# A change to a kernel

A Trainium2 kernel in raw Bass. Each change is traced through the code before it is run; then its result is given, and at the end why.

## The inputs

From the reference program:

~~~python
D_MODEL = 1024
BATCH = 1
SEQ = 256
DEPTH = 2
ROPE_THETA = 500000.0
EPS = 1e-6
NEG = -1e30
Q_BLOCK = 128
GROUP_WIDTH = D_MODEL // 4
D_MIX = 4 * GROUP_WIDTH
MLA_HEADS = 4
MLA_NOPE = 64
MLA_ROPE = 32
MLA_QK = MLA_NOPE + MLA_ROPE
MLA_V = GROUP_WIDTH // MLA_HEADS
MLA_Q_RANK = 256
MLA_KV_RANK = 128
CONV_WIDTH = 3
SG_CHUNK = 128
SG_GROUPS = 4
SG_GDIM = GROUP_WIDTH // SG_GROUPS
MOBA_HEADS = 4
MOBA_HD = GROUP_WIDTH // MOBA_HEADS
MOBA_ROT = MOBA_HD // 4
MOBA_BLOCK = 256
MOBA_TOPK = 3
SPLIT_SIZES = (
    MLA_Q_RANK, MLA_KV_RANK, MLA_ROPE, GROUP_WIDTH,
    GROUP_WIDTH, GROUP_WIDTH, GROUP_WIDTH, GROUP_WIDTH,
    GROUP_WIDTH, GROUP_WIDTH, GROUP_WIDTH,
    GROUP_WIDTH, GROUP_WIDTH, GROUP_WIDTH, GROUP_WIDTH,
)
D_IN = 3488
GRID_W = 64
N_HEADS = 16
HEAD_DIM = D_MODEL // N_HEADS
NA_ROWS = 8
NA_COLS = 16
NA_QCOLS = NA_COLS
NA_KCOLS = 2 * NA_COLS
GQA_KV_HEADS = 4
GQA_GROUP = N_HEADS // GQA_KV_HEADS
ROPE_THETA_2 = 10000.0
N_GROUPS = 4
TOP_K = 2
def setup_inputs(seed=0):
    out = dict(first_inputs(seed))
    for name, value in second_inputs(seed + 1).items():
        if name != "x":
            out[name + "_2"] = value
    return out
def setup_inputs(seed=0):
    import zlib
    import numpy as np
    out = dict(_drawn_inputs(seed))
    spreads = {}
    factors = {'mla_q_norm_g': 5.778,
     'mla_kv_norm_g': 4.991,
     'mla_q_g': 7.83,
     'mla_k_nope_g': 6.844,
     'mla_k_rope_g': 8.0,
     'sg_ln_g': 3.03,
     'sg_ln_b': 4.871,
     'moba_q_g': 7.915,
     'moba_k_g': 8.0,
     'ada_b_2': 4.471,
     'na_rpb_2': 7.134,
     'gqa_q_norm_2': 31.033,
     'gqa_k_norm_2': 29.135,
     'moe_b_group_2': 4.688,
     'moe_b_expert_2': 8.0}
    for name, (base, spread) in spreads.items():
        noise = np.random.default_rng([zlib.crc32(name.encode()), seed]).standard_normal(out[name].shape)
        drawn = base * np.exp(spread * noise) if base else spread * noise
        out[name] = __import__('jax').numpy.asarray(drawn.astype(out[name].dtype))
    for name, factor in factors.items():
        out[name] = (out[name] * factor).astype(out[name].dtype)
    return out
~~~

## The kernel

This version passes the check below. Parts that the changes do not touch are left out, as marked.

~~~python
from contextlib import ExitStack
import numpy as np
import concourse.bass as bass
from concourse import mybir
F32 = mybir.dt.float32
I32 = mybir.dt.int32
ALU = mybir.AluOpType
ACT = mybir.ActivationFunctionType
AX = mybir.AxisListType.X
P = 128
NT = 2
D = 1024
NC = 8
DEPTH = 2
EPS = 1e-6
LN_EPS = 1e-5
ALPHA = float((2 * DEPTH) ** 0.25)
NEG = -1e30
TWO_PI = 6.283185307179586
C1 = 6.28125
C2 = float(np.float32(round((TWO_PI - C1) * 2 ** 21) / 2 ** 21))
C3 = float(np.float32(TWO_PI - C1 - C2))
MAGIC = 12582912.0
CQ, CKV, KR, GA, CH, CB, CC, GB, SU, SV, GC, MQ, MK, MV, GD = (
    0, 256, 384, 416, 672, 928, 1184, 1440, 1696, 1952, 2208, 2464, 2720, 2976, 3232)
D_IN = 3488
R_QG, R_KN, R_KR, R_CW, R_LG, R_LB, R_DQ, R_DK, R_END = 0, 96, 160, 192, 960, 1216, 1472, 1536, 1600
K_ID, K_S1, K_S2, K_X1, K_X2, K_TRI, K_INV, K_DESC, K_COS, K_SIN, K_UP, K_SEL, K_IOTA, K_END = (
    0, 128, 256, 384, 512, 640, 896, 920, 928, 992, 1056, 1184, 1312, 1344)
RING = 5
EXTRA = 3
ORDER = (0, 2, 1, 3)
NE = 32
CAP = 32
A_BIG, A_XN, A_HT, A_YT, A_WA, A_SS, A_EE, A_ET, A_ROWS, A_UQ, A_UKV, A_SGW, A_CBC, A_END = (
    0, 6976, 9024, 11072, 13120, 15168, 17216, 19264, 21312, 22912, 23680, 24192, 24704, 24960)
LOOSE = "loose"
class Queue:
    def __init__(self, sem, serial):
        self.sem, self.serial, self.ops, self.n, self.seen = sem, serial, [], 0, {}
    def waits(self, after):
        out = []
        for t in after:
            for s, v in (t if isinstance(t, list) else [t]):
                if self.seen.get(s.name, 0) < v:
                    self.seen[s.name] = v
                    out.append((s, v))
        return out
    def now(self):
        return (self.sem, self.n)
    def do(self, fn, *after):
        w = self.waits([t for t in after if t is not LOOSE])
        if self.serial and self.n and LOOSE not in after:
            w += self.waits([(self.sem, self.n)])
        self.n += 1
        self.ops.append((w, fn, self.sem, 1))
        return (self.sem, self.n)
    def quiet(self, fn, *after):
        self.ops.append((self.waits(after), fn, None, 0))
    def dma(self, fn, sem, *after):
        self.ops.append((self.waits(after), fn, sem, 16))
    def wait(self, *after):
        self.ops.append((self.waits(after), None, None, 0))
    def branch(self, count, over, body, other, *after):
        self.ops.append((self.waits(after), None, None, 0))
        self.ops.append((count, over, body, other, None))
    def emit(self, eng):
        run(eng, self.ops)
# ... lines 69 to 85 left out
def program(nc, A, out):
    with ExitStack() as ctx:
        def sb(name, shape, dt=F32):
            return ctx.enter_context(nc.sbuf_tensor(name, shape, dt))
        def sem(name):
            return ctx.enter_context(nc.semaphore(name))
        ring = sb("ring", [P, RING, 4096])
        AR = sb("AR", [P, A_END])
        X = sb("X", [P, NT, D])
# ... lines 95 to 112 left out
        ones = sb("ones", [P, 128])
        st = sb("st", [P, 64])
        st2 = sb("st2", [P, 64])
        sm = sb("sm", [P, 2, 16])
        gates = sb("gates", [P, NT, NE])
        over = sb("over", [P, NT, NE])
        cnt = sb("cnt", [P, NE + 1], I32)
        def view(o, *dims):
            n = 1
            for d in dims:
                n *= d
            v = AR[:, o:o + n]
            if len(dims) == 2:
                v = v.rearrange("p (a b) -> p a b", a=dims[0])
            if len(dims) == 3:
                v = v.rearrange("p (a b c) -> p a b c", a=dims[0], b=dims[1])
            return v
        BIG = view(A_BIG, NT, D_IN)
        XN = view(A_XN, NT, D)
        HT = view(A_HT, NC, 256)
        YT = view(A_YT, NC, 256)
        WA = view(A_WA, 2048)
        SSF = view(A_SS, 2048)
        SS = [view(A_SS + 1024 * u, 4, 256) for u in range(2)]
        EE = [view(A_EE + 1024 * u, 4, 256) for u in range(2)]
        ET = [view(A_ET + 1024 * u, 8, 128) for u in range(2)]
# ... lines 139 to 143 left out
        LNG = view(A_WA, 2, D)
        JUNK = view(A_EE, D)
        GB_ = view(A_EE + 1024, D)
        TMP = view(A_ET, 512)
        banks = [ctx.enter_context(nc.psum_tensor(f"bk{i}", [P, 512], F32)) for i in range(8)]
        V = Queue(sem("s_v"), True)
        S = Queue(sem("s_s"), True)
        G = Queue(sem("s_g"), True)
        PE = Queue(sem("s_pe"), False)
        SP = Queue(sem("s_sp"), False)
# ... lines 154 to 161 left out
        s_out = sem("s_out")
        free = [[] for _ in range(8)]
# ... lines 164 to 167 left out
        n_pieces = [len(slots)]
        def piece(src, c, n, among=RING, first=None):
            s = min(range(among), key=lambda i: slot_age[i])
            slot_age[s] = n_pieces[0] if first is None else first
            n_pieces[0] += first is None
            dst = slots[s][:, 0:c * n].rearrange("p (c n) -> p c n", c=c)
            SP.dma(lambda e: e.dma_start(dst, src), slot_sem[s], slot_rel[s])
            slot_rel[s] = None
            slot_n[s] += 16
            return dst, (slot_sem[s], slot_n[s]), s
        def kxn(w, j0, n):
            return w[:, j0:j0 + n].rearrange("(p c) n -> p c n", p=P)
        def tt(q, o, a, b, op, *after):
            return q.do(lambda e: e.tensor_tensor(o, a, b, op), *after)
        def ts(q, o, a, s1, op0, s2, op1, *after):
            if s2 is None:
                return q.do(lambda e: e.tensor_scalar(o, a, s1, None, op0), *after)
            return q.do(lambda e: e.tensor_scalar(o, a, s1, s2, op0, op1), *after)
        def stt(o, a, s, b, op0, op1, *after):
            return V.do(lambda e: e.scalar_tensor_tensor(out=o, in0=a, scalar=s, in1=b, op0=op0, op1=op1), *after)
        def red(o, a, op, *after):
            return V.do(lambda e: e.tensor_reduce(o, a, AX, op), *after)
        def recip(o, a, *after):
            return V.do(lambda e: e.reciprocal(o, a), *after)
        def vcopy(o, a, *after):
            return V.do(lambda e: e.tensor_copy(o, a), *after)
        def act(o, a, f, *after, **kw):
            return S.do(lambda e: e.activation(o, a, f, **kw), *after)
        def mm(o, l, r, start, stop, *after):
            PE.quiet(lambda e: e.matmul(o, l, r, start=start, stop=stop), *after)
        def mml(o, l, r, start, stop, *after):
            return PE.do(lambda e: e.matmul(o, l, r, start=start, stop=stop), *after)
        ident = cst[:, K_ID:K_ID + 128]
        def tr(o, a, *after):
            k = a.shape[0]
            PE.quiet(lambda e: e.transpose(o, a, ident[0:k, 0:k]), *after)
        def trl(o, a, *after):
            k = a.shape[0]
            return PE.do(lambda e: e.transpose(o, a, ident[0:k, 0:k]), *after)
        def bcast(a, ax, n):
            u = a.unsqueeze(ax)
            sh = list(u.shape)
            sh[ax] = n
            return u.to_broadcast(sh)
        evac_turn = [0]
        def evac(o, a, *after, scale=None, on_v=None):
            evac_turn[0] ^= 1
            if evac_turn[0] if on_v is None else on_v:
                if scale is None:
                    return vcopy(o, a, LOOSE, *after)
                return ts(V, o, a, scale, ALU.mult, None, None, LOOSE, *after)
            if scale is None:
                return act(o, a, ACT.Copy, LOOSE, *after)
            return act(o, a, ACT.Copy, LOOSE, *after, scale=scale)
        def rsqrt(o, a, *after):
            n = a.shape[1]
            return G.do(lambda e: e.tensor_tensor(o, a, half[:, 0:n], ALU.pow), *after)
        def small(dst, src, s, *after):
            G.dma(lambda e: e.dma_start(dst, src), s, *after)
        SP.dma(lambda e: e.dma_start(cst[:, 0:K_S1], A["cst"][:, 0:K_S1]), s_x)
# ... lines 228 to 232 left out
        def layer_loads(l, *after):
            small(rows[:, :], A["rows"][l:l + 1, :].to_broadcast([P, R_END]), s_lay[l], *after)
            small(wuq, A["mla_w_uq"][l].rearrange("(p c) n -> p c n", p=P), s_lay[l])
            small(wukv, A["mla_w_ukv"][l], s_lay[l])
            small(sgw, A["sg_w"][l], s_lay[l])
            return (s_lay[l], 64)
# ... lines 239 to 259 left out
            def reduce_angle(dst, shift):
                ts(V, rk, ang, 1.0 / TWO_PI, ALU.mult, shift, ALU.add)
                ts(V, rk, rk, MAGIC, ALU.add, None, None)
                ts(V, rk, rk, MAGIC, ALU.subtract, None, None)
                stt(dst, rk, -C1, ang, ALU.mult, ALU.add)
                stt(dst, rk, -C2, dst, ALU.mult, ALU.add)
                return stt(dst, rk, -C3, dst, ALU.mult, ALU.add)
            def clamp_pi(dst):
                return ts(V, dst, dst, 3.1415925, ALU.min, -3.1415925, ALU.max)
# ... lines 269 to 275 left out
        fillers = []
        unread = [None]
        fill_banks = [[7]]
        def fill_bank():
            b = fill_banks[0].pop(0)
            fill_banks[0].append(b)
            return b
        def flush():
            f, unread[0] = unread[0], None
            if f:
                f()
        def fill(k=1):
            for _ in range(k):
                if fillers:
                    flush()
                    fillers.pop(0)()
        def fill_all():
            fill(len(fillers))
            flush()
        def to_cols(dst, src, fix, t_src, after_dst):
            out_t = []
            sv = [src[:, t, :].rearrange("p (k c) -> p c k", c=NC) for t in range(NT)]
# ... lines 298 to 311 left out
            return out_t
        def attend(groups, per=0):
            n = len(groups)
            t_qk, t_ex, t_rc = [None] * n, [None] * n, [None] * n
# ... lines 316 to 397 left out
                def scaled():
                    e = tt(V, g["out"].rearrange("p (a b) d -> p b a d", b=2),
                           bk[:, 0:256].rearrange("p (b a d) -> p b a d", b=2, a=2),
                           bcast(sm[:, u, 12:16].rearrange("p (b a) -> p b a", b=2), 3, 64), ALU.mult, tk, t_rc[j], LOOSE)
                    free[6] = [e]
                    done.append(e)
# ... lines 404 to 418 left out
            return done
        def ada(i):
            sel = cst[:, K_SEL:K_SEL + 128]
            def step(j):
                k, hf = divmod(j, 2)
                b = fill_bank()
                bk = banks[b]
                w, t_w, s = piece(kxn(A["ada_w"][i], 512 * j, 512), NC, 512)
                for c in range(NC):
                    q = c % 4
                    args = (bk[32 * q:32 * q + 32, :], cbc[:, c, :], w[:, c, :], c < 4, c >= 4)
                    if c == NC - 1:
                        tk = mml(*args)
                    else:
                        mm(*args, t_w, t_cb, free[b])
                slot_rel[s] = [tk]
                unread[0] = lambda: read(k, hf, b, tk)
            def read(k, hf, b, tk):
                bk = banks[b]
                e = act(mpart[:, :], bk[:, :], ACT.Copy, LOOSE, tk, mp_free[0])
                if k in (2, 5):
                    r = 32 * (2 * i + k // 3)
                    tk = mml(bk[:, :], sel, mpart[:, :], True, True, e)
                    o = grow[r:r + 1, 512 * hf:512 * hf + 512]
                    e = stt(o, bk[r:r + 1, :], 1.0, o, ALU.add, ALU.add, tk, t_small2, LOOSE)
                else:
                    rv = mpart[:, :].rearrange("p (k c) -> p c k", c=8)
                    ph = slice(64 * hf, 64 * hf + 64)
                    for c in range(8):
                        args = (bk[ph, c:c + 1], rv[:, c, :], sel[:, 0:1], True, True)
                        if c == 7:
                            tk = mml(*args)
                        else:
                            mm(*args, e)
                    e = stt(mod[ph, i, 8 * k:8 * k + 8], bk[ph, 0:8], 1.0 if k in (1, 4) else 0.0,
                            abc[ph, i, 8 * k:8 * k + 8], ALU.add, ALU.add, tk, t_small2, LOOSE)
                mp_free[0] = [tk]
                free[b] = [e]
                t_mod[i] = e
            return [lambda j=j: step(j) for j in range(12)]
        mp_free = [[]]
        t_mod = [None, None]
        def sect(o, n):
            return BIG[:, :, o:o + n]
        def plain(o, a, c, *after):
            return evac(o, a, *after, on_v=c // 2 % 2)
        def first_layer(l, t_x, t_lay):
            def fix(o, a, c, *after):
                return evac(o, a, *after, scale=ng[:, l, c:c + 1], on_v=c // 2 % 2)
# ... lines 468 to 471 left out
            t_rs = rsqrt(st2[:, 48:50], st[:, 32:34], t_b, t_half)
            def chunk(j0, n, t, w, t_w, b):
                for c in range(NC):
                    args = (banks[b][:, 0:n], HT[:, c, t * 128:(t + 1) * 128], w[:, c, :], c == 0, c == NC - 1)
                    if c == NC - 1:
                        return mml(*args)
                    mm(*args, t_w, t_h, free[b])
# ... lines 479 to 482 left out
            t_w_in = {}
            def segment(j0, n, name):
                got = []
                def step(t):
                    if not t:
                        got.append(piece(kxn(A["w_in"][l], j0, n), NC, n))
                    w, t_w, s = got[0]
                    b = fill_bank()
                    tk = chunk(j0, n, t, w, t_w, b)
                    if t:
                        slot_rel[s] = [tk]
                    unread[0] = lambda: read(t, b, tk)
                def read(t, b, tk):
                    e = act(BIG[:, t, j0:j0 + n], banks[b][:, 0:n], ACT.Copy, LOOSE, tk, t_rs, scale=st2[:, 48 + t:49 + t])
                    free[b] = [e]
                    t_w_in[name] = e
                    seen[name] = seen.get(name, 0) + 1
                return [lambda: step(0), lambda: step(1)]
            seen = {}
            def need(name):
                while seen.get(name, 0) < 2:
                    if fillers:
                        fill()
                    else:
                        flush()
                return t_w_in[name]
            Y = view(A_HT, NT, D)
# ... lines 510 to 512 left out
            zj = [a.rearrange("p (t n) -> p t n", t=NT) for a in zj] + [sect(CC, 256)]
            def gates_and_norm():
                t_all = [need(name) for name in ("v", "a", "b", "g", "s")]
                t_g.extend(act(sect(o, 256), sect(o, 256), ACT.Silu, t_all, LOOSE) for o in (GB, GC, GA, GD))
# ... lines 517 to 532 left out
                t_pre["g"] = tt(G, sect(GC, 256), sect(GC, 256), sect(SU, 256), ALU.mult)
            def conv():
                sh = [cst[:, K_S2:K_S2 + 128], cst[:, K_S1:K_S1 + 128], ident]
                xs = [cst[:, K_X2:K_X2 + 128], cst[:, K_X1:K_X1 + 128]]
# ... lines 537 to 547 left out
                def read():
                    e = tt(V, Y[:, :, 256:512], sect(GB, 256), banks[b][:, :].rearrange("p (t n) -> p t n", t=NT), ALU.mult,
                           tk, t_pre["g"], PE.now(), LOOSE)
                    free[b] = [e]
                unread[0] = read
            def spatial():
                b = fill_bank()
                for t in range(NT):
# ... lines 556 to 562 left out
                def read():
                    m = sect(SU, 256)
                    for t in range(NT):
                        e = tt(V, m[:, t, :].rearrange("p (g d) -> p g d", g=4),
                               banks[b][:, 256 * t:256 * t + 256].rearrange("p (g d) -> p g d", g=4),
                               bcast(sgb[:, l, :], 2, 64), ALU.add, tk, t_pre["g"], t_small2, LOOSE)
                    free[b] = [e]
                    done_y.append(tt(V, Y[:, :, 512:768], sect(GC, 256), m, ALU.mult, e, LOOSE))
# ... lines 571 to 578 left out
            for t in range(NT):
                tk = chunk(CQ, 416, t, w, t_w, 4 + t)
                e = evac(BIG[:, t, CQ:CQ + 416], banks[4 + t][:, 0:416], tk, t_rs, scale=st2[:, 48 + t:49 + t], on_v=t)
                free[4 + t] = [e]
                t_p.append(e)
            slot_rel[s] = [tk]
            if l == 0:
                SP.wait(t_small, t_lay)
            fill_banks[0] = [7, 6]
            assert not fillers
            fillers.extend(segment(MQ, 512, "qk") + segment(MV, 512, "v"))
            others = segment(GA, 512, "a") + segment(CB, 512, "b") + segment(GB, 512, "g") + segment(SV, 512, "s")
            mods = ada(l)
            for i in range(8):
                fillers.append(others[i])
                if i % 2:
                    fillers.append(mods.pop(0))
            rest = gates_and_norm, mods.pop(0), conv, mods.pop(0), spatial
            fillers.extend([*rest, *mods])
            fill()
            S3 = st[:, 0:6].rearrange("p (t n) -> p t n", t=NT)
            for t in range(NT):
                for o, n, k in ((0, 256, 0), (256, 128, 1), (384, 32, 2)):
                    t_sq = act(WA[:, 512 * t + o:512 * t + o + n], BIG[:, t, o:o + n], ACT.Square, t_p, t_x, LOOSE,
                               scale=float(np.float32(n) ** np.float32(-0.5)), accum_out=S3[:, t, k:k + 1])
            t_b = ts(V, st[:, 0:6], st[:, 0:6], EPS, ALU.add, None, None, t_sq)
            t_r = rsqrt(st2[:, 0:6], st[:, 0:6], t_b)
            R3 = st2[:, 0:6].rearrange("p (t n) -> p t n", t=NT)
            def rn(k, n):
                return R3[:, :, k:k + 1].to_broadcast([P, NT, n])
            def rowb(o, n):
                return bcast(rows[:, o:o + n], 1, NT)
# ... lines 611 to 633 left out
            QF = SSF[:, 1280:2048].rearrange("p (t n) -> p t n", t=NT)
            KV = YT[:, 0:4, :].rearrange("p a n -> p (a n)").rearrange("p (t n) -> p t n", t=NT)
# ... lines 636 to 668 left out
            KA = YT[:, 4:7, :].rearrange("p a n -> p (a n)").rearrange("p (t h d) -> p t h d", t=NT, h=4)
# ... lines 670 to 700 left out
            QAT = XN[0:96, 0, :].rearrange("p (h n) -> p h n", h=4)
            KAT = XN[0:96, 1, :].rearrange("p (h n) -> p h n", h=4)
# ... lines 703 to 725 left out
            x8 = [BIG[:, t, MQ:MQ + 512].rearrange("p (h d) -> p h d", h=8) for t in range(NT)]
            V.wait(t_r)
            for t in range(NT):
                tt(V, x8[t], x8[t], bcast(R12[:, t, :], 2, 64), ALU.mult, LOOSE)
# ... lines 730 to 737 left out
            QD = [WA[:, 256 * i:256 * i + 256] for i in range(2)]
            KD = [WA[:, 512 + 256 * i:768 + 256 * i] for i in range(2)]
# ... lines 740 to 767 left out
            V.wait(t_ma)
            S.wait(t_ma)
            fill_banks[0] = [7]
            t_o = attend(groups, 2)
            fill_banks[0] = [7, 6]
            while not done_y:
                if fillers:
                    fill()
                else:
                    flush()
            tt(V, Y[:, :, 0:256], sect(GA, 256), sect(CQ, 256), ALU.mult, t_g, LOOSE, t_o)
            t_y = [tt(V, Y[:, :, 768:1024], sect(GD, 256), sect(MQ, 256), ALU.mult, LOOSE), *done_y]
            fill()
# ... lines 781 to 798 left out
        t_x = t_in
# ... lines 800 to 803 left out
        def modulated(i, k, t_src):
            return to_cols(HT, X, lambda o, a, c, *after: modulate(i, k, o, a, c, c // 2 % 2, *after), t_src, [PE.now()])
        def modulate(i, k, o, a, c, on_v, *after):
            sc, sh = mod[:, i, 8 * (k + 1) + c:8 * (k + 1) + c + 1], mod[:, i, 8 * k + c:8 * k + c + 1]
            if on_v:
                return ts(V, o, a, sc, ALU.mult, sh, ALU.add, LOOSE, *after, t_mod[i])
            return act(o, a, ACT.Identity, LOOSE, *after, t_mod[i], bias=sh, scale=sc)
        def norm_rows(i, k, *after):
            s = s_row[2 * i + k]
            small(LNG[:, 0, :], A["ln_g"][i, k:k + 1, :].to_broadcast([P, D]), s, *after)
            small(LNG[:, 1, :], A["ln_b"][i, k:k + 1, :].to_broadcast([P, D]), s)
            return (s, 32)
        LNC = cst[:, K_S1:K_S1 + 64].rearrange("p (w n c) -> p w n c", w=2, n=4)
        COMB = cst[:, K_S1 + 64:K_S1 + 112].rearrange("p (n w c) -> p n w c", n=3, w=2)
        def norm_columns():
            for w, name in enumerate(("ln_g", "ln_b")):
                small(LNC[:, w], A[name].rearrange("i k (p c) -> p (i k) c", c=NC), s_lnc, PE.now())
            for n, (i, k) in enumerate(((0, 3), (1, 0), (1, 3))):
                sc, sh = mod[:, i, 8 * (k + 1):8 * (k + 1) + 8], mod[:, i, 8 * k:8 * k + 8]
                tt(V, COMB[:, n, 0], LNC[:, 0, n], sc, ALU.mult, (s_lnc, 32), t_mod)
                tt(V, COMB[:, n, 1], LNC[:, 1, n], sc, ALU.mult)
                t_comb[0] = tt(V, COMB[:, n, 1], COMB[:, n, 1], sh, ALU.add)
        t_comb = [None]
        bn_s = st[:, 0:24].rearrange("p (t c n) -> p t c n", t=NT, c=2)
        bn_a = st[:, 24:28].rearrange("p (t n) -> p t n", t=NT)
        def stats(t, c, src, *after):
            return V.do(lambda e: e.bn_stats(bn_s[:, t, c, :], src[:, t, 512 * c:512 * c + 512]), *after)
        def normed(t, src):
            V.do(lambda e: e.bn_aggr(bn_a[:, t, :], bn_s[:, t].rearrange("p c n -> p (c n)")))
            t_b = ts(V, st[:, 28 + t:29 + t], bn_a[:, t, 1:2], LN_EPS, ALU.add, None, None)
            t_r = rsqrt(st2[:, t:t + 1], st[:, 28 + t:29 + t], t_b)
            return ts(V, X[:, t, :], src[:, t, :], bn_a[:, t, 0:1], ALU.subtract, st2[:, t:t + 1], ALU.mult, t_r, LOOSE)
        def norm_cols(n, t, t_n):
            out_t = []
            xv = X[:, t, :].rearrange("p (k c) -> p c k", c=NC)
            old = [PE.now()]
            for h in range(2):
                b = 2 * t + h
                for a in range(4):
                    o = banks[b][:, 128 * a:128 * a + 128]
                    if a == 3:
                        tk = trl(o, xv[:, 4 * h + a, :])
                    else:
                        tr(o, xv[:, 4 * h + a, :], t_n, free[b])
                for a in range(4):
                    c = 4 * h + a
                    o, x = HT[:, c, 128 * t:128 * t + 128], banks[b][:, 128 * a:128 * a + 128]
                    sc, sh = COMB[:, n, 0, c:c + 1], COMB[:, n, 1, c:c + 1]
                    if t and h:
                        e = ts(V, o, x, sc, ALU.mult, sh, ALU.add, LOOSE, tk, old, t_comb[0])
                    else:
                        e = act(o, x, ACT.Identity, LOOSE, tk, old, t_comb[0], bias=sh, scale=sc)
                free[b] = [e]
                out_t.append(e)
            return out_t
        def finish(t_lr, *after):
            t_n = [tt(G, X[:, t, :], X[:, t, :], LNG[:, 0, :], ALU.mult, t_lr, *after, LOOSE) for t in range(NT)]
            t_n = [tt(G, X[:, t, :], X[:, t, :], LNG[:, 1, :], ALU.add, t_n[t], LOOSE) for t in range(NT)]
            return t_n[-1]
        def gate_rows(i, k, half_, bank, *after):
            r = 32 * (2 * i + k)
            return mml(banks[bank][:, :], ones[r:r + 1, :], grow[r:r + 1, 512 * half_:512 * half_ + 512], True, True,
                       free[bank], t_mod[i], t_half, *after)
# ... lines 867 to 902 left out
        BF = view(A_BIG, NT * D_IN)
        def neighbourhood(t_h):
            QT = BF[:, 0:2048].rearrange("p (b n) -> p b n", b=8)
            KT = BF[:, 2048:4096].rearrange("p (b n) -> p b n", b=8)
            VV = BF[:, 4096:6144].rearrange("p (t n) -> p t n", t=NT)
            BB = view(A_WA, 2, 1024)
# ... lines 909 to 962 left out
        def gqa(t_h, t_fin):
            QKV = BF[:, 0:3072].rearrange("p (t n) -> p t n", t=NT)
            QT = BF[:, 3072:5120].rearrange("p (b n) -> p b n", b=8)
            KT = BF[:, 5120:6144].rearrange("p (b n) -> p b n", b=4)
            KDUP = view(A_SS + 1024, NT * 4, 128).rearrange("p (t j) (u d) -> p t j u d", t=NT, u=2)
            GT = [[view(6144 + 256 * w + 128 * f, NT * 2 * 2, 16).rearrange("p (t a o) d -> p t a o d", t=NT, a=2)
# ... lines 969 to 976 left out
            t_k = []
            def columns(j, t_x):
                for t in range(NT):
                    b = 2 * (j % 2) + t
                    for i in range(4):
                        o = banks[b][:, i * 128:(i + 1) * 128]
                        a = QKV[:, t, 512 * j + 128 * i:512 * j + 128 * i + 128] if j < 2 else \
                            KDUP[:, t, i].rearrange("p u d -> p (u d)")
                        if i == 3:
                            tk = trl(o, a)
                        else:
                            tr(o, a, t_x, free[b])
                    dst = QT[:, 4 * j:4 * j + 4, t * 128:(t + 1) * 128] if j < 2 else KT[:, :, t * 128:(t + 1) * 128]
                    e = evac(dst, banks[b][:, :].rearrange("p (b n) -> p b n", b=4), tk, on_v=t)
                    free[b] = [e]
                    t_k.append(e)
            t_x, t_values = [], []
            for j in range(3):
# ... lines 995 to 1009 left out
                        free[b] = [e]
                        t_q.append(e)
                slot_rel[s] = [tk]
                if j:
                    columns(j - 1, t_x)
                nh = 8 if j < 2 else 4
                x = QKV[:, :, 512 * j:512 * j + 64 * nh].rearrange("p t (h d) -> p t h d", d=64)
                sq = view(A_SS, NT * nh, 64)
                t_v = V.now()
                t_a = [act(sq[:, nh * t:nh * t + nh, :], x[:, t], ACT.Square, t_q[t], t_v, LOOSE) for t in range(NT)]
                ss = [st[:, nh * t:nh * t + nh] for t in range(NT)]
                sr = [st2[:, nh * t:nh * t + nh] for t in range(NT)]
                t_r = []
                for t in range(NT):
# ... lines 1024 to 1042 left out
                for x1, x2, m in turns:
                    tt(V, x1, m[0], m[1], ALU.subtract, LOOSE)
                    t_x = tt(V, x2, m[2], m[3], ALU.add, LOOSE)
            V.wait(t_x)
            for t in range(NT):
                t_x = vcopy(KDUP[:, t], bcast(x[:, t], 2, 2), LOOSE)
            columns(2, t_x)
            for b, t, tk in t_values:
                e = act(QKV[:, t, 1280:1536], banks[b][:, 0:256], ACT.Copy, LOOSE, tk)
# ... lines 1052 to 1062 left out
        ACC = view(A_SS, NT, D)
        SEL = [view(A_EE + 1024 * t, NE, CAP) for t in range(NT)]
        XG = [view(A_ET + 1024 * u, NC, 128) for u in range(2)]
        YS = view(A_ROWS, D)
        GS = [view(A_ROWS + 1024 + 256 * u, NT, 128) for u in range(2)]
        GST = [view(A_ROWS + 1536 + 256 * u, 256) for u in range(2)]
        AT = [view(A_ROWS + 2048 + 512 * u, 4, 128) for u in range(2)]
        AA = [view(A_ROWS + 3072 + 128 * u, 128) for u in range(2)]
        SG = [view(A_ROWS + 3328 + 128 * u, 128) for u in range(2)]
        def router(i, t_h):
            RT = view(A_SS, 1024)
            def rt(o, *dims):
                return view(A_SS + o, *dims)
            bk = banks[4]
# ... lines 1077 to 1087 left out
            L = rt(0, NT, 36)
# ... lines 1089 to 1092 left out
            def first_max(lv, n, m, oh):
                tmp = rt(72, NT, n)
                red(m, lv, ALU.max)
                tt(V, tmp, lv, bcast(m, 2, n), ALU.is_equal)
                tt(V, tmp, tmp, bcast(desc[:, 8 - n:8], 1, NT), ALU.mult)
                red(rt(88, NT), tmp, ALU.max)
                return tt(V, oh, tmp, bcast(rt(88, NT), 2, n), ALU.is_equal)
# ... lines 1100 to 1111 left out
            asg = rt(256, NT, 32)
            t_as = tt(V, asg.rearrange("p t (g e) -> p t g e", g=4), bcast(ohg, 3, 8), bcast(both, 2, 4), ALU.mult)
            t_d = tt(V, eg, lg, bcast(mg, 2, 4), ALU.subtract, LOOSE)
            t_e = act(eg, eg, ACT.Exp, t_d)
            up = cst[:, K_UP:K_UP + 128]
            bk = banks[5]
            mm(bk[:, 0:32], up, asg[:, 0, :], True, True, t_as, free[5], t_half)
            mm(bk[:, 32:64], up, asg[:, 1, :], True, False)
            mm(bk[:, 32:64], ones[:, :], asg[:, 0, :], False, True)
            mm(bk[:, 64:96], ones[:, :], asg[:, 0, :], True, False)
            t_po = mml(bk[:, 64:96], ones[:, :], asg[:, 1, :], False, True)
            t_d = tt(V, rt(90, NT), m2, m1, ALU.subtract)
            e2 = rt(90, NT)
            t_e2 = act(e2, e2, ACT.Exp, t_d)
            zg, z2 = rt(320, NT), rt(322, NT)
            red(zg, eg, ALU.add, t_e)
            ts(V, z2, e2, 1.0, ALU.add, None, None, t_e2)
            tt(V, zg, zg, z2, ALU.mult)
            recip(zg, zg)
            tt(V, oh2, oh2, bcast(e2, 2, 8), ALU.mult)
            tt(V, oh1, oh1, oh2, ALU.add)
            tt(V, oh1, oh1, bcast(zg, 2, 8), ALU.mult)
            pm = rt(324, NT, 32)
            stt(pm, bk[:, 0:64].rearrange("p (t e) -> p t e", t=NT), 1.0, asg, ALU.add, ALU.mult, t_po)
            t_pm = ts(V, pm, pm, -1.0, ALU.add, None, None)
            t_sel = []
            for e0, ne in ((0, 4), (4, NE - 4)):
                for t in range(NT):
                    tk = tt(V, SEL[t][:, e0:e0 + ne, :], bcast(cst[:, K_IOTA:K_IOTA + CAP], 1, ne),
                            bcast(pm[:, t, e0:e0 + ne], 2, CAP), ALU.is_equal, t_pm, LOOSE)
                t_sel.append(tk)
            for t in range(NT):
                t_ga = tt(V, gates[:, t, :].rearrange("p (g e) -> p g e", g=4), bcast(ohg[:, t, :], 2, 8),
                          bcast(oh1[:, t, :], 1, 4), ALU.mult, LOOSE)
            stt(over[:, :, :], pm, CAP - 0.5, gates[:, :, :], ALU.is_gt, ALU.mult)
            vcopy(cnt[:, 0:NE], bk[:, 64:96])
            red(rt(388, 1), bk[:, 64:96], ALU.max)
            free[5] = [V.now()]
            t_cnt = vcopy(cnt[:, NE:NE + 1], rt(388, 1))
            return [t_sel[0]] + [t_sel[1]] * (NE // 4 - 1), t_ga, t_cnt
        G2 = [mpart[:, :], view(12288, 512)]
        t_g2 = [None, None]
        def moe(i, t_sel, t_ga, t_fin):
            among = RING + EXTRA
            at_free, gs_free = [[], []], [[], []]
            def gather(q):
                u = q % 2
                for b in range(2):
                    for cc in range(4):
                        c = 4 * b + cc
                        for t in range(NT):
                            args = (banks[b][:, 128 * cc:128 * cc + 128], X[:, t, :].rearrange("p (k c) -> p c k", c=NC)[:, c, :],
                                    SEL[t][:, 4 * q:4 * q + 4, :].rearrange("p e s -> p (e s)"), t == 0, t == 1)
                            if cc == 3 and t:
                                tk = mml(*args)
                            else:
                                mm(*args, t_sel[q], t_fin, free[b])
                    for cc in range(4):
                        c = 4 * b + cc
                        e = modulate(i, 3, XG[u][:, c, :], banks[b][:, 128 * cc:128 * cc + 128], c, b, tk, xg_free[u])
                    free[b] = [e]
                    t_xg[q].append(e)
                for t in range(NT):
                    e = tt(V, GS[u][:, t, :].rearrange("p (e s) -> p e s", e=4), SEL[t][:, 4 * q:4 * q + 4, :],
                           bcast(gates[:, t, 4 * q:4 * q + 4], 2, CAP), ALU.mult, gs_free[u], t_sel[q], t_ga, LOOSE)
                for t in range(NT):
                    if t:
                        tk = trl(banks[4][:, 128:256], GS[u][:, 1, :])
                    else:
                        tr(banks[4][:, 0:128], GS[u][:, 0, :], e, free[4])
                e = vcopy(GST[u], banks[4][:, 0:256], tk, gs_free[u], LOOSE)
                free[4] = [e]
                t_gst[q] = e
# ... lines 1185 to 1188 left out
            for q in range(NE // 4):
                u = q % 2
                t_at = []
                def turn(j, t_a):
                    v = j % 2
                    tk = trl(banks[4][:, 0:128], AA[v], t_a, free[4])
                    e = vcopy(AT[u][:, j, :], banks[4][:, 0:128], tk, at_free[u], LOOSE)
                    free[4] = [e]
                    aa_free[v] = [tk]
                    t_at.append(e)
                pend = None
                for j in range(4):
                    v = j % 2
                    bk = banks[2 + v]
                    for m, name in enumerate(("moe_w_gate", "moe_w_up")):
                        w, t_w, s = piece(A[name][i, 4 * q + j].rearrange("(p c) n -> p c n", p=P), NC, 512, among)
                        for c in range(NC):
                            for f in range(4):
                                args = (bk[32 * f:32 * f + 32, 128 * m:128 * m + 128], XG[u][:, c, 32 * j:32 * j + 32],
                                        w[:, c, 128 * f:128 * f + 128], c == 0, c == NC - 1)
                                if c == NC - 1 and f == 3:
                                    tk = mml(*args)
                                else:
                                    mm(*args, t_w, t_xg[q], free[2 + v])
                        slot_rel[s] = [tk]
                    t_s = act(SG[v], bk[:, 0:128], ACT.Silu, tk, aa_done[v], LOOSE)
                    t_a = tt(V, AA[v], bk[:, 128:256], SG[v], ALU.mult, t_s, aa_free[v], LOOSE)
                    aa_done[v] = [t_a]
                    free[2 + v] = [t_a]
                    if pend:
                        turn(*pend)
                    pend = (j, t_a)
                xg_free[u] = [tk]
                turn(*pend)
                wd = [piece(A["moe_w_down"][i, 4 * q + 2 * e:4 * q + 2 * e + 2, :, 512 * n:512 * n + 512].rearrange(
                    "j (f p) n -> p (j f) n", p=P), NC, 512, among) for n in range(2) for e in range(2)]
                if q + 1 < NE // 4:
                    gather(q + 1)
                for n in range(2):
                    for f in range(4):
                        for j in range(4):
                            w, t_w, s = wd[2 * n + j // 2]
                            args = (banks[5 + n][32 * j:32 * j + 32, :], AT[u][:, j, 32 * f:32 * f + 32],
                                    w[:, 4 * (j % 2) + f, :], f == 0, f == 3)
                            if f == 3 and j == 3:
                                tk = mml(*args)
                            else:
                                mm(*args, t_w, t_at, free[5 + n])
                    for e in range(2):
                        slot_rel[wd[2 * n + e][2]] = [tk]
                    e = tt(V, YS[:, 512 * n:512 * n + 512], banks[5 + n][:, :], G2[n], ALU.mult, tk, ys_free[n], t_g2[n], LOOSE)
                    free[5 + n] = [e]
                    t_ys[n] = e
                at_free[u] = [tk]
                for n in range(2):
                    for t in range(NT):
                        b = (7, 4, 2, 3)[2 * n + t]
                        tk = mml(banks[b][:, :], GST[u][:, 128 * t:128 * t + 128], YS[:, 512 * n:512 * n + 512], True, True,
                                 t_ys[n], t_gst[q], free[b])
                        o = ACC[:, t, 512 * n:512 * n + 512]
                        if q:
                            e = tt(V, o, o, banks[b][:, :], ALU.add, tk, t_acc[2 * n + t], LOOSE)
                        else:
                            e = stt(o, X[:, t, 512 * n:512 * n + 512], ALPHA, banks[b][:, :], ALU.mult, ALU.add, tk, t_fin, LOOSE)
                        free[b] = [e]
                        t_acc[2 * n + t] = e
                        if q == NE // 4 - 1:
                            stats(t, n, ACC, e, LOOSE)
                    ys_free[n] = [tk]
                gs_free[u] = [tk]
        aa_free = [[], []]
        aa_done = [[], []]
        t_acc = [None] * 4
        ys_free = [[], []]
        t_ys = [None, None]
        def overflow(i, t_cnt):
            q = {n: Queue(sem(f"s_o{n}{i}"), n in "vs") for n in ("v", "s", "pe")}
            OV, OS, OP = q["v"], q["s"], q["pe"]
            OD = Queue(sem(f"s_osp{i}"), False)
# ... lines 1268 to 1355 left out
        for i in range(DEPTH):
# ... lines 1357 to 1363 left out
            else:
                t_y = gqa(t_h, t_acc)
                t_lr = norm_rows(i, 0, t_y)
                t_h = project(i, A["gqa_w_o"][0], XN, t_y)
            t_fin = finish(t_lr, PE.now(), V.now())
            t_sel, t_ga, t_cnt = router(i, t_h)
            t_lr = norm_rows(i, 1, t_fin)
            moe(i, t_sel, t_ga, t_fin)
            overflow(i, t_cnt)
            t_n = [normed(t, ACC) for t in range(NT)]
            if i + 1 < DEPTH:
                t_h = [norm_cols(2 * i + 1, t, t_n[t]) for t in range(NT)]
                finish(t_lr, PE.now(), t_n)
                continue
            for t in range(NT):
                tk = tt(V, X[:, t, :], X[:, t, :], LNG[:, 0, :], ALU.mult, t_lr)
                tk = tt(V, X[:, t, :], X[:, t, :], LNG[:, 1, :], ALU.add)
                SP.dma(lambda e, t=t: e.dma_start(out[P * t:P * t + P, :], X[:, t, :]), s_out, tk)
        SP.wait((s_out, 16 * NT))
        block = ctx.enter_context(nc.Block())
        @block.sync
        def _(eng):
            SP.emit(eng)
        @block.gpsimd
        def _(eng):
            G.emit(eng)
        @block.scalar
        def _(eng):
            S.emit(eng)
        @block.vector
        def _(eng):
            V.emit(eng)
        @block.tensor
        def _(eng):
            PE.emit(eng)
def constants():
# ... lines 1400 to 1406 left out
    k[:, K_TRI + 128:K_TRI + 256] = np.where(t <= s, 0.0, NEG)
    k[:, K_UP:K_UP + 128] = s < t
    k[0::32, K_SEL:K_SEL + 128] = 1.0
    k[:, K_IOTA:K_IOTA + 32] = np.arange(32)
    k[:, K_INV:K_INV + 16] = np.power(500000.0, -np.arange(16) * 2.0 / 32)
    k[:, K_INV + 16:K_INV + 24] = np.power(500000.0, -np.arange(8) * 2.0 / 16)
    k[:, K_DESC:K_DESC + 8] = np.arange(8, 0, -1)
    tok = np.arange(256)
    inv = (10000.0 ** (-np.arange(16) / 16)).astype(np.float32)
    for a, pos in enumerate((tok // 64, tok % 64)):
        ang = (pos.astype(np.float32)[:, None] * inv).astype(np.float64).reshape(2, P, 16)
# ... lines 1418 to 1421 left out
def bias_tiles(rpb):
    h = rpb.shape[0]
    q, k = np.meshgrid(np.arange(64), np.arange(64), indexing="ij")
    start = np.clip(q - 8, 0, 48)
    ok = (k >= start) & (k < start + 16)
    b = np.full((h, 15, 64, 64), NEG, np.float32)
    b[:, :, ok] = rpb[:, :, (k - q + 15)[ok]]
    r = np.arange(4)
    full = b[:, (r[None, :] - r[:, None]) + 7]
    full = full.transpose(0, 1, 3, 2, 4).reshape(h, 2, P, 256)
    full = full.reshape(4, 4, 2, P, 256)[:, list(ORDER)]
    return np.ascontiguousarray(full.transpose(2, 0, 3, 1, 4)).reshape(8, P, 1024)
def kernel(**inputs):
# ... lines 1435 to 1437 left out
    L = DEPTH
    def cols(v, c):
        return np.ascontiguousarray(v.reshape(L, P, c).transpose(1, 0, 2))
# ... lines 1441 to 1474 left out
    arrays, args = {}, {}
    for name, v in lay.items():
        v = np.ascontiguousarray(v)
        arrays[f"in_{name}"] = v
        args[name] = nc.dram_tensor(f"in_{name}", v.shape, mybir.dt.from_np(v.dtype), kind="ExternalInput").ap()
    out = nc.dram_tensor("out_x", (256, D), F32, kind="ExternalOutput").ap()
# ... lines 1481 to 1484 left out
~~~

## The check

Each version is built for the chip and then run in the instruction-level simulator with its race detector on. The run must end, and the outputs must be finite and agree with the reference within bounds. A version can fail by a data race, a semaphore race, a deadlock, NaN or inf, wrong values, a read of memory that it has not written, or a refusal by the build. The simulator fills memory that was never written with NaN and refuses most reads of bytes that still belong to an earlier tile.

## Change 1, to the kernel above

~~~diff
--- before.py
+++ after.py
@@ -32,6 +32,8 @@
 ORDER = (0, 2, 1, 3)
 NE = 32
 CAP = 32
+FILL = ("qqvvmsmsssssssmPmmCmmmmmSmm", "qqvvmsmsssssssmPmmCmmmmmSmm")
+PER = 1
 A_BIG, A_XN, A_HT, A_YT, A_WA, A_SS, A_EE, A_ET, A_ROWS, A_UQ, A_UKV, A_SGW, A_CBC, A_END = (
     0, 6976, 9024, 11072, 13120, 15168, 17216, 19264, 21312, 22912, 23680, 24192, 24704, 24960)
 LOOSE = "loose"
@@ -586,15 +588,10 @@
                 SP.wait(t_small, t_lay)
             fill_banks[0] = [7, 6]
             assert not fillers
-            fillers.extend(segment(MQ, 512, "qk") + segment(MV, 512, "v"))
-            others = segment(GA, 512, "a") + segment(CB, 512, "b") + segment(GB, 512, "g") + segment(SV, 512, "s")
-            mods = ada(l)
-            for i in range(8):
-                fillers.append(others[i])
-                if i % 2:
-                    fillers.append(mods.pop(0))
-            rest = gates_and_norm, mods.pop(0), conv, mods.pop(0), spatial
-            fillers.extend([*rest, *mods])
+            steps = {"q": segment(MQ, 512, "qk"), "v": segment(MV, 512, "v"), "m": ada(l),
+                     "s": segment(GA, 512, "a") + segment(CB, 512, "b") + segment(GB, 512, "g") + segment(SV, 512, "s"),
+                     "P": [gates_and_norm], "C": [conv], "S": [spatial]}
+            fillers.extend(steps[k].pop(0) for k in FILL[l])
             fill()
             S3 = st[:, 0:6].rearrange("p (t n) -> p t n", t=NT)
             for t in range(NT):
@@ -768,7 +765,7 @@
             V.wait(t_ma)
             S.wait(t_ma)
             fill_banks[0] = [7]
-            t_o = attend(groups, 2)
+            t_o = attend(groups, PER)
             fill_banks[0] = [7, 6]
             while not done_y:
                 if fillers:
@@ -828,10 +825,12 @@
         bn_a = st[:, 24:28].rearrange("p (t n) -> p t n", t=NT)
         def stats(t, c, src, *after):
             return V.do(lambda e: e.bn_stats(bn_s[:, t, c, :], src[:, t, 512 * c:512 * c + 512]), *after)
-        def normed(t, src):
+        def deviation(t):
             V.do(lambda e: e.bn_aggr(bn_a[:, t, :], bn_s[:, t].rearrange("p c n -> p (c n)")))
             t_b = ts(V, st[:, 28 + t:29 + t], bn_a[:, t, 1:2], LN_EPS, ALU.add, None, None)
-            t_r = rsqrt(st2[:, t:t + 1], st[:, 28 + t:29 + t], t_b)
+            return rsqrt(st2[:, t:t + 1], st[:, 28 + t:29 + t], t_b)
+        def normed(t, src, t_r=None):
+            t_r = t_r or deviation(t)
             return ts(V, X[:, t, :], src[:, t, :], bn_a[:, t, 0:1], ALU.subtract, st2[:, t:t + 1], ALU.mult, t_r, LOOSE)
         def norm_cols(n, t, t_n):
             out_t = []
@@ -1010,8 +1009,9 @@
                         free[b] = [e]
                         t_q.append(e)
                 slot_rel[s] = [tk]
-                if j:
-                    columns(j - 1, t_x)
+                if j == 1:
+                    columns(0, t_x)
+                t_q1 = t_x
                 nh = 8 if j < 2 else 4
                 x = QKV[:, :, 512 * j:512 * j + 64 * nh].rearrange("p t (h d) -> p t h d", d=64)
                 sq = view(A_SS, NT * nh, 64)
@@ -1043,6 +1043,7 @@
                 for x1, x2, m in turns:
                     tt(V, x1, m[0], m[1], ALU.subtract, LOOSE)
                     t_x = tt(V, x2, m[2], m[3], ALU.add, LOOSE)
+            columns(1, t_q1)
             V.wait(t_x)
             for t in range(NT):
                 t_x = vcopy(KDUP[:, t], bcast(x[:, t], 2, 2), LOOSE)
@@ -1117,9 +1118,9 @@
             bk = banks[5]
             mm(bk[:, 0:32], up, asg[:, 0, :], True, True, t_as, free[5], t_half)
             mm(bk[:, 32:64], up, asg[:, 1, :], True, False)
-            mm(bk[:, 32:64], ones[:, :], asg[:, 0, :], False, True)
-            mm(bk[:, 64:96], ones[:, :], asg[:, 0, :], True, False)
-            t_po = mml(bk[:, 64:96], ones[:, :], asg[:, 1, :], False, True)
+            t_po = mml(bk[:, 32:64], ones[:, :], asg[:, 0, :], False, True)
+            mm(banks[7][:, 0:32], ones[:, :], asg[:, 0, :], True, False, free[7])
+            t_ct = mml(banks[7][:, 0:32], ones[:, :], asg[:, 1, :], False, True)
             t_d = tt(V, rt(90, NT), m2, m1, ALU.subtract)
             e2 = rt(90, NT)
             t_e2 = act(e2, e2, ACT.Exp, t_d)
@@ -1132,8 +1133,7 @@
             tt(V, oh1, oh1, oh2, ALU.add)
             tt(V, oh1, oh1, bcast(zg, 2, 8), ALU.mult)
             pm = rt(324, NT, 32)
-            stt(pm, bk[:, 0:64].rearrange("p (t e) -> p t e", t=NT), 1.0, asg, ALU.add, ALU.mult, t_po)
-            t_pm = ts(V, pm, pm, -1.0, ALU.add, None, None)
+            t_pm = stt(pm, bk[:, 0:64].rearrange("p (t e) -> p t e", t=NT), 1.0, asg, ALU.add, ALU.mult, t_po)
             t_sel = []
             for e0, ne in ((0, 4), (4, NE - 4)):
                 for t in range(NT):
@@ -1143,10 +1143,10 @@
             for t in range(NT):
                 t_ga = tt(V, gates[:, t, :].rearrange("p (g e) -> p g e", g=4), bcast(ohg[:, t, :], 2, 8),
                           bcast(oh1[:, t, :], 1, 4), ALU.mult, LOOSE)
-            stt(over[:, :, :], pm, CAP - 0.5, gates[:, :, :], ALU.is_gt, ALU.mult)
-            vcopy(cnt[:, 0:NE], bk[:, 64:96])
-            red(rt(388, 1), bk[:, 64:96], ALU.max)
-            free[5] = [V.now()]
+            stt(over[:, :, :], pm, CAP + 0.5, gates[:, :, :], ALU.is_gt, ALU.mult)
+            vcopy(cnt[:, 0:NE], banks[7][:, 0:32], t_ct)
+            red(rt(388, 1), banks[7][:, 0:32], ALU.max)
+            free[5] = free[7] = [V.now()]
             t_cnt = vcopy(cnt[:, NE:NE + 1], rt(388, 1))
             return [t_sel[0]] + [t_sel[1]] * (NE // 4 - 1), t_ga, t_cnt
         G2 = [mpart[:, :], view(12288, 512)]
@@ -1171,6 +1171,8 @@
                         e = modulate(i, 3, XG[u][:, c, :], banks[b][:, 128 * cc:128 * cc + 128], c, b, tk, xg_free[u])
                     free[b] = [e]
                     t_xg[q].append(e)
+            def gates_by_slot(q):
+                u = q % 2
                 for t in range(NT):
                     e = tt(V, GS[u][:, t, :].rearrange("p (e s) -> p e s", e=4), SEL[t][:, 4 * q:4 * q + 4, :],
                            bcast(gates[:, t, 4 * q:4 * q + 4], 2, CAP), ALU.mult, gs_free[u], t_sel[q], t_ga, LOOSE)
@@ -1209,7 +1211,7 @@
                                 if c == NC - 1 and f == 3:
                                     tk = mml(*args)
                                 else:
-                                    mm(*args, t_w, t_xg[q], free[2 + v])
+                                    mm(*args, t_w, t_xg[q][c // 4], free[2 + v])
                         slot_rel[s] = [tk]
                     t_s = act(SG[v], bk[:, 0:128], ACT.Silu, tk, aa_done[v], LOOSE)
                     t_a = tt(V, AA[v], bk[:, 128:256], SG[v], ALU.mult, t_s, aa_free[v], LOOSE)
@@ -1217,6 +1219,8 @@
                     free[2 + v] = [t_a]
                     if pend:
                         turn(*pend)
+                    else:
+                        gates_by_slot(q)
                     pend = (j, t_a)
                 xg_free[u] = [tk]
                 turn(*pend)
@@ -1224,7 +1228,7 @@
                     "j (f p) n -> p (j f) n", p=P), NC, 512, among) for n in range(2) for e in range(2)]
                 if q + 1 < NE // 4:
                     gather(q + 1)
-                for n in range(2):
+                def down(n):
                     for f in range(4):
                         for j in range(4):
                             w, t_w, s = wd[2 * n + j // 2]
@@ -1239,8 +1243,8 @@
                     e = tt(V, YS[:, 512 * n:512 * n + 512], banks[5 + n][:, :], G2[n], ALU.mult, tk, ys_free[n], t_g2[n], LOOSE)
                     free[5 + n] = [e]
                     t_ys[n] = e
-                at_free[u] = [tk]
-                for n in range(2):
+                    at_free[u] = [tk]
+                def combine(n):
                     for t in range(NT):
                         b = (7, 4, 2, 3)[2 * n + t]
                         tk = mml(banks[b][:, :], GST[u][:, 128 * t:128 * t + 128], YS[:, 512 * n:512 * n + 512], True, True,
@@ -1252,10 +1256,16 @@
                             e = stt(o, X[:, t, 512 * n:512 * n + 512], ALPHA, banks[b][:, :], ALU.mult, ALU.add, tk, t_fin, LOOSE)
                         free[b] = [e]
                         t_acc[2 * n + t] = e
-                        if q == NE // 4 - 1:
-                            stats(t, n, ACC, e, LOOSE)
                     ys_free[n] = [tk]
-                gs_free[u] = [tk]
+                    gs_free[u] = [tk]
+                    if q == NE // 4 - 1:
+                        for t in range(NT):
+                            stats(t, n, ACC, t_acc[2 * n + t], LOOSE)
+                order = (down, 0), (down, 1), (combine, 0), (combine, 1)
+                if q == NE // 4 - 1:
+                    order = (down, 0), (combine, 0), (down, 1), (combine, 1)
+                for f, n in order:
+                    f(n)
         aa_free = [[], []]
         aa_done = [[], []]
         t_acc = [None] * 4
@@ -1370,15 +1380,17 @@
             t_lr = norm_rows(i, 1, t_fin)
             moe(i, t_sel, t_ga, t_fin)
             overflow(i, t_cnt)
-            t_n = [normed(t, ACC) for t in range(NT)]
+            t_r = [deviation(t) for t in range(NT)]
+            t_n = [normed(t, ACC, t_r[t]) for t in range(NT)]
             if i + 1 < DEPTH:
                 t_h = [norm_cols(2 * i + 1, t, t_n[t]) for t in range(NT)]
                 finish(t_lr, PE.now(), t_n)
                 continue
-            for t in range(NT):
-                tk = tt(V, X[:, t, :], X[:, t, :], LNG[:, 0, :], ALU.mult, t_lr)
-                tk = tt(V, X[:, t, :], X[:, t, :], LNG[:, 1, :], ALU.add)
-                SP.dma(lambda e, t=t: e.dma_start(out[P * t:P * t + P, :], X[:, t, :]), s_out, tk)
+            parts = [(V, 0, 0, D), (V, 1, 0, 640), (G, 1, 640, D)]
+            t_m = [tt(q, X[:, t, a:b], X[:, t, a:b], LNG[:, 0, a:b], ALU.mult, t_lr, t_n[t], LOOSE) for q, t, a, b in parts]
+            t_o = [tt(q, X[:, t, a:b], X[:, t, a:b], LNG[:, 1, a:b], ALU.add, tk, LOOSE) for (q, t, a, b), tk in zip(parts, t_m)]
+            for t in range(NT):
+                SP.dma(lambda e, t=t: e.dma_start(out[P * t:P * t + P, :], X[:, t, :]), s_out, t_o[t:2 * t + 1])
         SP.wait((s_out, 16 * NT))
         block = ctx.enter_context(nc.Block())
         @block.sync
@@ -1407,7 +1419,7 @@
     k[:, K_TRI + 128:K_TRI + 256] = np.where(t <= s, 0.0, NEG)
     k[:, K_UP:K_UP + 128] = s < t
     k[0::32, K_SEL:K_SEL + 128] = 1.0
-    k[:, K_IOTA:K_IOTA + 32] = np.arange(32)
+    k[:, K_IOTA:K_IOTA + 32] = np.arange(1, 33)
     k[:, K_INV:K_INV + 16] = np.power(500000.0, -np.arange(16) * 2.0 / 32)
     k[:, K_INV + 16:K_INV + 24] = np.power(500000.0, -np.arange(8) * 2.0 / 16)
     k[:, K_DESC:K_DESC + 8] = np.arange(8, 0, -1)
~~~

### Trace

1. Hunks in order.
 - `FILL`, `PER`: two constants, no memory.
 - Fillers: order of the `w_in` segments, `ada`, P, C, S. Touches ring slots 0–4, banks 7/6, BIG, mpart, mod.
 - `attend(groups, PER)`: one filler per turn, bank 7.
 - `deviation` split from `normed`: `st[:,24:30]`, `st2[:,0:2]`.
 - gqa: `columns(1)` moves after the loop, banks 2/3.
 - Router: counts move from bank 5 columns 64:96 to bank 7 columns 0:32. `pm` loses its minus one, and the threshold becomes `CAP + 0.5`.
 - moe: `gates_by_slot` split off (GS, GST, bank 4), finer `t_xg` wait, `down`/`combine` functions (banks 5, 6, 7, 4, 2, 3), stats moved.
 - Tail: X finished by V and G, `s_out` DMAs.
 - `K_IOTA` becomes 1..32.

2. FILL count. The string is `qqvv`, `m`, `s`, `m`, `sssssss`, `m`, `P`, `mm`, `C`, `mmmmm`, `S`, `mm`. That gives q=2, v=2, s=1+7=8, m=1+1+1+2+5+2=12, and P, C, S one each, 27 in all. The lists hold 2, 2, 8, 12, 1, 1, 1, so no pop meets an empty list and none is left over. P sits at index 15, after all eight s steps, and `fill` flushes before it pops, so every `seen[name]` is 2 and `need` does not recurse. C follows P, so `t_pre["g"]` exists. S comes last of the three.

3. Could a ring slot be reused while held? Segment "a" takes a slot in step 0, then an `ada` step takes another before step 1 sets `slot_rel[s]`. `piece` picks the smallest age of 5, and the held slot is the newest. Later s pairs are adjacent or have no more than one piece between them. The held slot is never chosen, so `slot_rel` is never None there.

4. Does Y overwrite HT while segments still read it? Y is `view(A_HT, NT, D)`. Its first printed writer is conv's read, which waits `PE.now()`. At index 18 all segment matmuls are already queued, so the wait covers them. Spatial's Y write follows on V.

5. With `PER` 1 fewer fillers run inside attend. Afterwards `while not done_y` keeps filling or flushing, and `done_y` gains its entry in spatial's read. The two last m steps follow S: `fill()` takes one, and the rest must be drained in left-out lines before `t_mod` is used. `fill_all` is defined, but its call is not printed. The insides of gates_and_norm and the `zj` region are also left out, so a scratch overlap with attend cannot be excluded. `ada` now starts at index 4, not 6. `t_cb` and `t_small2` are waited in it, and their definitions are unseen.

6. `deviation`. For t=0, V runs bn_aggr and adds LN_EPS, then G takes the power after `t_b`. For t=1 the columns are `bn_a[:,1]`, `st[:,29]`, `st2[:,1]`, disjoint from t=0. `normed` then waits `t_r[t]`, whose G op waited a V op after bn_aggr, so mean and deviation are both ready despite LOOSE. ACC was covered by bn_aggr's serial wait. Callers with two arguments still get `deviation(t)`.

7. gqa. At j=1 `columns(0, t_x)` gets j=0's token. At j=2 `t_q1 = t_x` runs before the rope update, so it holds j=1's token. After the loop `columns(1, t_q1)` reads QKV 512:1024, and j=2 rewrites 1024:1280 only. It writes QT blocks 4:8 from banks 2/3. The j=2 projection matmuls preceded `columns(1)` before the change too, so `t_values` banks meet no new writer. `columns(2)` uses banks 0/1, and KDUP is still written after `V.wait(t_x)`. No cycle: PE waits V's j=1 result, which V issues before the evacuations.

8. Router banks. Bank 5: columns 0:32 start and stop; 32:64 start, then start=False on the same columns. As the Trainium skill's PSUM page states, a start clears the bits of the whole bank on the quadrants its output touches, and here none falls between the two matmuls of a group. Bank 7: start, then accumulate on the same 32 columns, after `free[7]`. PE had already waited `t_as` and `t_half`. V reads bank 5 after `t_po` while PE may write bank 7, which is a different bank. The vcopy waits `t_ct`, and the reduce is serial behind it. `free[5] = free[7] = [V.now()]` shares one list, but the printed code rebinds entries and never mutates them. combine's bank 7 matmul waits it.

9. Router values. An assigned token with exclusive count r now has pm=r+1, matching iota r+1 for r=0..31. An unassigned token has pm=0, and iota starts at 1, so it matches nothing. Overflow: r=31 gives 32 < 32.5, not over; r=32 gives 33, over. Before, 31 < 31.5 and 32 > 31.5. The results are the same. The printed constant holds exactly 32 values. Another user of `K_IOTA` in left-out lines would be shifted; none is printed.

10. `gates_by_slot`. It runs at j=0 of each q, since `pend` is None only there. `tk` and `e` are locals set before use. GS[u] waits `gs_free[u]`, last set by combine(1) of q-2, so GST[u]'s readers are done. Bank 4: transposes wait `free[4]`, which holds the V read from combine (0, t=1) of q-1. The copy then sets it, and `turn(0)` in j=1 waits it. Does PE deadlock on the GS op? V issues GS after `t_a`, which depends on j=0's gate/up matmuls, already earlier on PE. No cycle. `t_gst[q]` is set before combine(q).

11. `t_xg[q][c // 4]`. gather appends b=0 (ScalarE, c 0..3), then b=1 (VectorE, c 4..7), so the indices are 0 and 1. The c=7, f=3 matmul carries no wait, but f=0..2 of c=7 wait index 1 ahead of it on the same queue. XG chunks 0..3 end with the last ScalarE token, and its semaphore count includes the earlier three.

12. `down`/`combine`. For q=0..6 the order is as before. At q=7: down(0) on bank 5 writes YS 0:512; combine(0) uses banks 7 and 4; down(1) uses bank 6; combine(1) uses banks 2 and 3. Each half reads its own YS half after `t_ys[n]`. `slot_rel` of `wd[2n], wd[2n+1]` is set in down(n). `at_free[u]` ends with down(1)'s token. Stats (t, n) wait `t_acc[2n+t]` and write `bn_s[:, t, n]`; all four precede `overflow`, as they did.

13. Tail. V handles t=0 whole and t=1 columns 0:640; G takes 640:1024. All wait `t_lr` and `t_n[t]`; the add waits its own multiply. Is the slice right? `t_o[0:1]` is one token and `t_o[1:3]` is two, and `waits` accepts a list. Both row DMAs are fully ordered. G's operands are all SBUF, which it may access.

14. Weighing. No printed line gives a fault. The riskiest new access is the count in bank 7, closed by `free[7]` before it and `t_ct` after. The remaining risk is the reordered fillers against left-out scratch in gates_and_norm, conv and attend, where a data race would be the likely form. The forecast is a pass.

Verdict before the run: it passes the check (chance of passing: 85 in 100).

### Result

The version passed the check.

## Why change 1 passed

A near version failed with a data race:

~~~text
PsumBankConflict: PSUM bank conflict (core 0): DVE READ(bk5) and the earlier PE WRITE(bk5) both use PSUM bank 5, partitions 0-31, and nothing orders them: the earlier instruction is PE instruction #1337 and engine DVE is only synchronized with PE instructions through #1335.
Prior Instruction I-10519 :  PE Matmult out=[dt.float32@bk5_set+64:[[512, 128], [1, 32]]] in=[dt.float32@AR_set+15456:[[24960, 128], [1, 32]], dt.float32@ones_set:[[128, 128], [1, 128]]] start_tensor_calc=False stop_tensor_calc=True tile_size=(128, 128) tile_position=(0, 0)  update:S[s_pe]++1
[cut]
~~~

From that version to this one:

~~~diff
--- before.py
+++ after.py
@@ -1120,6 +1120,6 @@
             mm(bk[:, 32:64], up, asg[:, 1, :], True, False)
             t_po = mml(bk[:, 32:64], ones[:, :], asg[:, 0, :], False, True)
-            mm(bk[:, 64:96], ones[:, :], asg[:, 0, :], True, False)
-            t_ct = mml(bk[:, 64:96], ones[:, :], asg[:, 1, :], False, True)
+            mm(banks[7][:, 0:32], ones[:, :], asg[:, 0, :], True, False, free[7])
+            t_ct = mml(banks[7][:, 0:32], ones[:, :], asg[:, 1, :], False, True)
             t_d = tt(V, rt(90, NT), m2, m1, ALU.subtract)
             e2 = rt(90, NT)
@@ -1145,7 +1145,7 @@
                           bcast(oh1[:, t, :], 1, 4), ALU.mult, LOOSE)
             stt(over[:, :, :], pm, CAP + 0.5, gates[:, :, :], ALU.is_gt, ALU.mult)
-            vcopy(cnt[:, 0:NE], bk[:, 64:96], t_ct)
-            red(rt(388, 1), bk[:, 64:96], ALU.max)
-            free[5] = [V.now()]
+            vcopy(cnt[:, 0:NE], banks[7][:, 0:32], t_ct)
+            red(rt(388, 1), banks[7][:, 0:32], ALU.max)
+            free[5] = free[7] = [V.now()]
             t_cnt = vcopy(cnt[:, NE:NE + 1], rt(388, 1))
             return [t_sel[0]] + [t_sel[1]] * (NE // 4 - 1), t_ga, t_cnt
~~~

The riskiest spot is the split of the router's last five matmuls. In the passing kernel `t_po` sat on the fifth and last, so the `stt` reading `bk[:, 0:64]` waited for every bank 5 write. The change moves `t_po` to the third, and two count matmuls follow it on PE while VectorE may already read bank 5. The lines that keep this right put the counts in `banks[7][:, 0:32]`, behind `free[7]`, and make `vcopy(cnt[:, 0:NE], ...)` wait for `t_ct`. `free[5] = free[7] = [V.now()]` then protects the next writer of each bank.

The near version left the counts in `bk[:, 64:96]`. Its message names the `bk5_set+64` write, PE #1337, which updates `s_pe` and so is `t_ct`'s matmul. VectorE was synchronized only through #1335, likely `t_po`. The reader is not printed in the message; it is likely the `stt` on columns 0:64. Disjoint columns do not help. The deciding rule, in the message and in the Trainium skill's PSUM page, is that two engines may not touch one bank in the same partitions or quadrant unordered. The copy of the counts already waited for `t_ct` there, so the missing order concerned an earlier read.

On a chip. No chip run of this version is shown, and a pass in the simulator leaves that open.

The trace in hindsight. The forecast was right. Step 8 decided it: V reads bank 5 after `t_po` "while PE may write bank 7, which is a different bank", and the copy waits for `t_ct`.

Step 5 is false where it says "`fill()` takes one, and the rest must be drained". By the printed lines, `done_y` gains spatial's entry in the flush of a `fill` that then pops the first trailing m step. The later `fill()` pops the second, if attend has not. No filler is left, only a pending read. This assumes no left-out line fills `done_y` earlier.

Steps 4, 5, 7 and 9 rest partly on left-out lines: the `zj` region, gates_and_norm, the gqa projection and other users of `K_IOTA`. The pass settles those doubts for the simulator's check only.

To carry over. When a completion token moves to an earlier matmul of a group sharing a PSUM bank, list every later PE write to that bank and check that each read by another engine waits for it, is itself waited for by that write, or uses another bank or quadrant, even when the columns are disjoint.
